# A change to a kernel

A Trainium2 kernel in Tile for eight cores. Each change is traced through the code before it is run; then its result is given, and at the end why.

## The inputs

From the reference program:

~~~python
D_MODEL = 2048
BATCH = 1
SEQ = 512
DEPTH = 1
D_MIX = D_MODEL
D_ATT = D_MIX // 2
D_RNN = D_MIX - D_ATT
N_Q_HEADS = 16
N_KV_GROUPS = 4
HEADS_PER_GROUP = N_Q_HEADS // N_KV_GROUPS
HEAD_DIM = D_ATT // N_Q_HEADS
D_KV = N_KV_GROUPS * HEAD_DIM
CMP_BLOCK = 32
CMP_STRIDE = 16
CMP_HIDDEN = 4 * HEAD_DIM
SEL_BLOCK = 64
SEL_TOP_N = 8
WINDOW = 512
Q_CHUNK = 128
N_BRANCH = 3
RNN_BLOCKS = 8
RNN_BLOCK_DIM = D_RNN // RNN_BLOCKS
CONV_WIDTH = 4
LRU_C = 8.0
D_FF = 4 * D_MODEL
EPS = 1e-6
NEG = -1e30
FORCE_SCORE = 1e9
SPLIT_SIZES = [D_ATT] + [D_KV] * 6 + [N_BRANCH * N_Q_HEADS, D_RNN, D_RNN]
D_IN = sum(SPLIT_SIZES)
SPLIT_POINTS = [int(v) for v in np.cumsum(SPLIT_SIZES)[:-1]]
kernel_name = "hymba_nsa_rglru_sandwich_adaln_block"
_first_inputs = setup_float32
_narrow_inputs = setup_float32
~~~

The reference program's inputs, by name, type and shape, before any split over the cores:

~~~text
x: bfloat16 [1, 512, 2048]
c: bfloat16 [1, 2048]
w_ada: bfloat16 [1, 2048, 12288]
b_ada: bfloat16 [1, 12288]
g_pre_mix: bfloat16 [1, 2048]
g_post_mix: bfloat16 [1, 2048]
g_pre_mlp: bfloat16 [1, 2048]
g_post_mlp: bfloat16 [1, 2048]
w_in: bfloat16 [1, 2048, 4656]
cmp_w1_k: bfloat16 [1, 2048, 256]
cmp_w2_k: bfloat16 [1, 256, 64]
cmp_pe_k: bfloat16 [1, 32, 64]
cmp_w1_v: bfloat16 [1, 2048, 256]
cmp_w2_v: bfloat16 [1, 256, 64]
cmp_pe_v: bfloat16 [1, 32, 64]
conv_w: bfloat16 [1, 4, 1024]
conv_b: bfloat16 [1, 1024]
w_rg_a: bfloat16 [1, 8, 128, 128]
b_rg_a: bfloat16 [1, 1024]
w_rg_x: bfloat16 [1, 8, 128, 128]
b_rg_x: bfloat16 [1, 1024]
lru_lambda: bfloat16 [1, 1024]
g_grp_att: bfloat16 [1, 1024]
g_grp_rnn: bfloat16 [1, 1024]
w_out: bfloat16 [1, 2048, 2048]
w_ff1: bfloat16 [1, 2048, 8192]
w_ff2: bfloat16 [1, 8192, 2048]
~~~

## The kernel

This version passes the check below.

~~~python
from concourse import mybir, bass
bf = mybir.dt.bfloat16
f32 = mybir.dt.float32
f32r = mybir.dt.float32r
ALU = mybir.AluOpType
AF = mybir.ActivationFunctionType
AX = mybir.AxisListType
G8 = [list(range(8))]
EPS = 1e-6
NEG = -1e30
def input_shard_spec():
    return {
        "w_ff1": (None, None, ("core_a", "core_b", "hbm")),
        "w_ff2": (None, ("core_a", "core_b", "hbm"), None),
    }
def kernel(tc, ins, outs):
    nc = tc.nc
    pid = nc.partition_id()
    V, A, PL, PE = nc.vector, nc.scalar, nc.gpsimd, nc.tensor
    loads, small = [], []
    later = lambda o, i: small.append((o, i))
    def load(out, in_, throttle=True):
        inst = nc.sync.dma_start(out=out, in_=in_)
        if throttle:
            if len(loads) >= 4:
                tc.add_manual_dep(
                    inst.ins, loads[-4].ins.name,
                    mybir.DependencyInfo(mybir.DependencyClass.Sync, mybir.DependencyReason.DATA),
                    reason="load window")
            loads.append(inst)
        if small and len(loads) > 12:
            nc.sync.dma_start(out=small[0][0], in_=small[0][1])
            small.pop(0)
        return inst
    with tc.sbuf_pool(name="sb", bufs=1) as sb, tc.sbuf_pool(name="wk", bufs=2) as wk, \
            tc.psum_pool(name="acc", bufs=3) as acc, tc.psum_pool(name="psm", bufs=3) as psm, \
            tc.psum_pool(name="pst", bufs=2) as pst:
        def c8(shape, name, dt=bf):
            return wk.tile(shape, dt, name=name, tag="c8", bufs=5)
        def x16(shape, dt, name, t):
            return wk.tile(shape, dt, name=name, tag="x16" + t, bufs=2)
        def kt2(shape, name, dt=bf):
            return wk.tile(shape, dt, name=name, tag="k2", bufs=6)
        def kt1(name):
            return wk.tile([128, 512], bf, name=name, tag="P", bufs=9)
        sload = lambda o, i: nc.sync.dma_start(out=o, in_=i)
        aload = lambda o, i: nc.scalar.dma_start(out=o, in_=i)
        def load_k(t, src, parts):
            n = 16 // parts
            for b in range(parts):
                load(t[:, b * n:(b + 1) * n], src[:, b * n:(b + 1) * n])
        craw = sb.tile([128, 16], bf, name="craw")
        sload(craw[:], ins["c"][0].rearrange("(p k) -> p k", k=16))
        wada = ins["w_ada"][0].rearrange("(p k) n -> p k n", k=16)
        def load_ada(a):
            t = c8([128, 16, 256], "ada")
            load_k(t, wada[:, :, bass.ds(pid * 256 + a * 2048, 256)], 4)
            return t
        ada = {1: load_ada(1)}
        para = sb.tile([128, 128], bf, name="para")
        bada = ins["b_ada"][0].rearrange("(a n) -> a n", a=6)
        cols = lambda nm: ins[nm][0].rearrange("(k p) -> k p", p=128)
        aload(para[0:6, :], bada[:, bass.ds(pid * 256, 128)])
        aload(para[6:12, :], bada[:, bass.ds(pid * 256 + 128, 128)])
        aload(para[12:28, :], cols("g_pre_mix"))
        parb = sb.tile([128, 128], bf, name="parb")
        for n, nm in enumerate(["g_post_mix", "g_pre_mlp", "g_post_mlp"]):
            later(parb[16 * n:16 * n + 16, :], cols(nm))
        later(parb[48:52, :], ins["conv_w"][0][:, bass.ds(pid * 128, 128)])
        for n, nm in enumerate(["conv_b", "b_rg_a", "b_rg_x", "lru_lambda", "g_grp_att", "g_grp_rnn"]):
            later(parb[52 + n:53 + n, :], ins[nm][:, bass.ds(pid * 128, 128)])
        later(parb[58:74, :], ins["cmp_pe_k"][0].rearrange("(a b) d -> a (b d)", b=2))
        later(parb[74:90, :], ins["cmp_pe_v"][0].rearrange("(a b) d -> a (b d)", b=2))
        xnat = x16([128, 4, 2048], bf, "xnat", "c")
        for i in range(4):
            for h in range(2):
                load(xnat[:, i, h * 1024:(h + 1) * 1024], ins["x"][0][i * 128:(i + 1) * 128, h * 1024:(h + 1) * 1024])
        win = ins["w_in"][0].rearrange("(k p) n -> p k n", p=128)
        wkv = c8([128, 16, 256], "wkv")
        load_k(wkv, win[:, :, bass.ds(pid * 256 + 1024, 256)], 4)
        ada[0] = load_ada(0)
        wxy = c8([128, 2, 16, 128], "wxy")
        load_k(wxy[:, 0], win[:, :, bass.ds(pid * 128 + 2608, 128)], 4)
        wq = wk.tile([128, 16, 128], bf, name="wq", tag="c4", bufs=2)
        load_k(wq, win[:, :, bass.ds(pid * 128, 128)], 4)
        wrg = sb.tile([128, 2, 128], bf, name="wrg")
        sload(wrg[:, 0, :], ins["w_rg_a"][0][bass.ds(pid, 1), :, :].rearrange("o a b -> (o a) b"))
        sload(wrg[:, 1, :], ins["w_rg_x"][0][bass.ds(pid, 1), :, :].rearrange("o a b -> (o a) b"))
        load_k(wxy[:, 1], win[:, :, bass.ds(pid * 128 + 3632, 128)], 4)
        wg = sb.tile([128, 16, 6], bf, name="wg")
        sload(wg[:], win[:, :, bass.ds(pid * 6 + 2560, 6)])
        Wq32 = c8([128, 16, 128], "wq32", f32r)
        ident = sb.tile([128, 128], bf, name="ident")
        PL.memset(ident[:], 0.0)
        PL.affine_select(out=ident[:], in_=ident[:], compare_op=ALU.not_equal, fill=1.0, base=0,
                         pattern=[[-1, 128]], channel_multiplier=1)
        cmask = sb.tile([128, 128], bf, name="cmask")
        cmaskc = sb.tile([128, 4, 32], bf, name="cmaskc")
        rv = sb.tile([128, 1], f32, name="rv")
        ones = sb.tile([128, 128], bf, name="ones")
        V.memset(ones[:], 1.0)
        J = sb.tile([128, 128], f32, name="J")
        onesf = sb.tile([128, 128], f32, name="onesf")
        V.memset(onesf[:], 1.0)
        gsel = sb.tile([128, 6], f32r, name="gsel")
        mhalf = sb.tile([128, 8], f32, name="mhalf")
        V.memset(mhalf[:], -0.5)
        def late_consts():
            PL.memset(cmask[:], 0.0)
            PL.affine_select(out=cmask[:], in_=cmask[:], compare_op=ALU.is_ge, fill=NEG, base=0,
                             pattern=[[-1, 128]], channel_multiplier=1)
            PL.memset(cmaskc[:], 0.0)
            PL.affine_select(out=cmaskc[:], in_=cmaskc[:], compare_op=ALU.is_ge, fill=NEG, base=-31,
                             pattern=[[128, 4], [-16, 32]], channel_multiplier=1)
            PL.memset(rv[:], 1.0)
            PL.affine_select(out=rv[:], in_=rv[:], compare_op=ALU.is_ge, fill=0.0, base=-31,
                             pattern=[[0, 1]], channel_multiplier=1)
            PL.memset(J[:], 0.0)
            for base in range(-112, 128, 16):
                PL.affine_select(out=J[:], in_=J[:], compare_op=ALU.not_equal, fill=1.0, base=base,
                                 pattern=[[-1, 128]], channel_multiplier=1)
            PL.memset(gsel[:].bitcast(f32), 0.0)
            for base in range(0, 128, 32):
                PL.affine_select(out=gsel[:].bitcast(f32), in_=gsel[:].bitcast(f32), compare_op=ALU.not_equal, fill=1.0, base=-base,
                                 pattern=[[-1, 6]], channel_multiplier=1)
        order = tc.manual_schedule(engines={mybir.EngineType.PE, mybir.EngineType.Activation, mybir.EngineType.DVE, mybir.EngineType.Pool})
        order.__enter__()
        cth = sb.tile([128, 16], f32, name="cth")
        A.activation(cth[:], craw[:], AF.Tanh, scale=0.5)
        cact = sb.tile([128, 16], bf, name="cact")
        V.scalar_tensor_tensor(cact[:], cth[:], 1.0, craw[:], ALU.add, ALU.mult)
        xT = [x16([128, 8, 512], f32r, f"xT{h}", "a") for h in range(2)]
        sq4 = sb.tile([128, 4], f32, name="sq4")
        junk = wk.tile([128, 2048], bf, name="junk", tag="c4", bufs=2)
        def xtile(i):
            for h in range(2):
                tp = acc.tile([128, 8, 128], bf, name="tpx", tag="acc") if h else psm.tile([128, 8, 128], bf, name="tpx", tag="S")
                for m in range(8):
                    PE.transpose(tp[:, m, :], xnat[:, i, (h * 8 + m) * 128:(h * 8 + m + 1) * 128], ident[:])
                V.tensor_copy(xT[h][:, 0:5, i * 128:(i + 1) * 128], tp[:, 0:5])
                A.copy(xT[h][:, 5:8, i * 128:(i + 1) * 128], tp[:, 5:8])
        def xk(k):
            return xT[k // 8][:, k % 8, :]
        ppa = pst.tile([128, 128], bf, name="ppa", tag="t")
        PE.transpose(ppa[:, 0:28], para[0:28, :], ident[0:28, 0:28])
        pca = sb.tile([128, 28], f32, name="pca")
        V.tensor_copy(pca[:], ppa[:, 0:28])
        gpm = pca[:, 12:28]
        def modvec(a, out):
            ps = pst.tile([128, 2], f32, name="psada", tag="t")
            for b in range(2):
                for k in range(16):
                    PE.matmul(ps[:, b:b + 1], ada[a][:, k, b * 128:(b + 1) * 128], cact[:, k:k + 1],
                              start=k == 0, stop=k == 15)
            V.scalar_tensor_tensor(out, ps[:], 0.5, pca[:, a:a + 7:6], ALU.mult, ALU.add)
        Wkv32 = x16([128, 16, 256], f32r, "wkv32", "c")
        Wr32 = x16([128, 2, 16, 128], f32r, "wr32", "b")
        kvr = x16([64, 8, 512], f32r, "kvr", "b")
        wg32 = sb.tile([128, 16, 32], f32r, name="wg32")
        PL.memset(wg32[:].bitcast(f32), 0.0)
        mine1 = sb.tile([128, 2], f32, name="mine1")
        mine0 = sb.tile([128, 2], f32, name="mine0")
        sc1 = sb.tile([128, 8, 2], f32, name="sc1")
        sh1 = sb.tile([128, 8, 2], f32, name="sh1")
        a1 = sb.tile([128, 16], f32, name="a1")
        shl = sb.tile([128, 16, 2], bf, name="shl")
        rs4 = sb.tile([128, 4], f32, name="rs4")
        rsb = kt2([128, 512], "rsb", f32)
        bias = sb.tile([128, 6], f32, name="bias")
        V.memset(bias[:, 5:6], 0.0)
        def proj(w, cn=128):
            ps = acc.tile([128, 512], f32, name="pacc", tag="acc")
            for k in range(16):
                PE.matmul(ps[0:cn, :], w(k), xk(k), start=k == 0, stop=k == 15)
            return ps
        def biasvec(w, j, cn=128):
            pb = pst.tile([128, 2], f32, name="pb", tag="t")
            for k in range(16):
                PE.matmul(pb[0:cn, :], w(k), shl[:, k, :], start=k == 0, stop=k == 15)
            V.tensor_reduce(bias[0:cn, j:j + 1], pb[0:cn, :], axis=AX.X, op=ALU.add)
        def rowscaled(ps, cn=128):
            t = kt2([128, 512], "tq", f32)
            V.tensor_tensor(t[0:cn, :], ps[0:cn, :], rsb[0:cn, :], ALU.mult)
            return t
        def wscale(dst, src, both=True):
            for k in range(16):
                if both and k % 8 in (1, 4, 6):
                    A.activation(dst[:, k, :], src[:, k, :], AF.Copy, scale=a1[:, k:k + 1])
                else:
                    V.tensor_scalar(dst[:, k, :], src[:, k, :], a1[:, k:k + 1], None, ALU.mult)
        modvec(1, mine1[:])
        with tc.collective(replica_groups=G8, shared_outs=[sc1[:], sh1[:], kvr[:]], sems=3) as cc:
            inc = cc.remote_dma_broadcast_einops(sc1[:], mine1[:], remote_sem=cc.sems[0], repeat="R p f -> S p R f")
            late_consts()
            cc.wait_inc(cc.sems[0], inc, acquire=[sc1[:]])
            for i in range(3):
                xtile(i)
            V.scalar_tensor_tensor(a1[:], sc1[:].rearrange("p r f -> p (r f)"), 1.0, gpm, ALU.add, ALU.mult)
            xtile(3)
            wscale(Wkv32, wkv, False)
            for i in range(4):
                A.activation(junk[:], xnat[:, i, :], AF.Square, accum_out=sq4[:, i:i + 1])
            ps0 = proj(lambda k: Wkv32[:, k, 0:128])
            modvec(0, mine0[:])
            inc = cc.remote_dma_broadcast_einops(sh1[:], mine0[:], remote_sem=cc.sems[1], repeat="R p f -> S p R f")
            V.tensor_scalar(rs4[:], sq4[:], 1.0 / 2048, EPS, ALU.mult, ALU.add)
            PL.tensor_tensor(rs4[:], rs4[:], mhalf[:, 0:4], ALU.pow)
            cc.wait_inc(cc.sems[1], inc, acquire=[sh1[:]])
            ps1 = proj(lambda k: Wkv32[:, k, 128:256])
            shf = sh1[:].rearrange("p r f -> p (r f)")
            V.tensor_copy(shl[:, :, 0], shf)
            V.tensor_tensor(shl[:, :, 1], shf, shl[:, :, 0], ALU.subtract)
            dgf = kt2([128, 512], "dgf", f32)
            for i in range(4):
                V.tensor_scalar(dgf[:, i * 128:(i + 1) * 128], ident[:], rs4[:, i:i + 1], None, ALU.mult)
            wscale(Wr32[:, 0], wxy[:, 0])
            pR = psm.tile([128, 512], f32, name="S", tag="S")
            for i in range(4):
                PE.matmul(pR[:, i * 128:(i + 1) * 128], onesf[:], dgf[:, i * 128:(i + 1) * 128], start=True, stop=True)
            for half_ in range(2):
                biasvec(lambda k: wkv[:, k, half_ * 128:half_ * 128 + 128], half_)
            V.tensor_copy(rsb[:], pR[:])
            t0 = rowscaled(ps0)
            t1 = rowscaled(ps1)
            kvs = x16([64, 8, 512], f32r, "kvs", "c")
            for half, t in ((0, t0), (1, t1)):
                for g in range(2):
                    s = (half * 2 + g) * 2
                    rows = slice(g * 64, g * 64 + 64)
                    A.activation(kvs[:, s, :], t[rows, :], AF.Identity, bias=bias[rows, half:half + 1])
                    V.tensor_scalar(kvs[:, s + 1, :], t[rows, :], bias[rows, half:half + 1], None, ALU.add)
            inc = cc.remote_dma_broadcast_einops(kvr[:], kvs[:], remote_sem=cc.sems[2], rearrange="R p S f -> S p R f")
            cc.wait_inc(cc.sems[2], inc, acquire=[kvr[:]])
        w1c, w2c = [], []
        for nm in "kv":
            t = c8([128, 16, 256], "w1" + nm)
            load_k(t, ins["cmp_w1_" + nm][0].rearrange("(k p) n -> p k n", p=128), 4)
            w1c.append(t)
            t = sb.tile([128, 2, 64], bf, name="w2" + nm)
            sload(t[:], ins["cmp_w2_" + nm][0].rearrange("(k p) n -> p k n", p=128))
            w2c.append(t)
        ada[2] = load_ada(2)
        xs = sb.tile([128, 2, 512], bf, name="xs")
        xrows = ins["x"][0].rearrange("(i r) c -> r i c", i=4)
        for n in range(8):
            sload(xs[n * 16:n * 16 + 16].rearrange("p h (i c) -> p (h i) c", i=2),
                  xrows[bass.ds(pid * 16, 16), :, n * 256:(n + 1) * 256])
        wscale(Wq32, wq)
        psx = proj(lambda k: Wr32[:, 0, k, :])
        biasvec(lambda k: wxy[:, 0, k, :], 2)
        xp = sb.tile([128, 516], bf, name="xp")
        V.memset(xp[:, 0:4], 0.0)
        t = rowscaled(psx)
        A.activation(xp[:, 4:516], t[:], AF.Identity, bias=bias[:, 2:3])
        ppb = pst.tile([128, 128], bf, name="ppb", tag="t")
        PE.transpose(ppb[:, 0:90], parb[0:90, :], ident[0:90, 0:90])
        pc = sb.tile([128, 90], f32, name="pc")
        V.tensor_copy(pc[:], ppb[:, 0:90])
        gpo, gpl, gpp = (pc[:, 16 * n:16 * n + 16] for n in range(3))
        convw, convb = pc[:, 48:52], pc[:, 52:53]
        lam, gatt, grnn = pc[:, 55:56], pc[:, 56:57], pc[:, 57:58]
        V.tensor_tensor(wg32[:, :, 0:6], wg[:], a1[:].unsqueeze(2).to_broadcast([128, 16, 6]), ALU.mult)
        pebf = sb.tile([128, 32], bf, name="pebf")
        V.tensor_copy(pebf[:], ppb[:, 58:90])
        cdiag = sb.tile([128, 4, 128], bf, name="cdiag")
        for k in range(4):
            V.tensor_scalar(cdiag[:, k, :], ident[:], convw[:, k:k + 1], None, ALU.mult)
        lt = sb.tile([128, 8], f32, name="lt")
        V.tensor_scalar(lt[:, 0:1], lam, -1.0, None, ALU.mult)
        V.tensor_tensor(lt[:, 1:2], lam, lt[:, 0:1], ALU.max)
        A.activation(lt[:, 2:3], lt[:, 1:2], AF.Exp, scale=-1.0)
        A.activation(lt[:, 3:4], lt[:, 2:3], AF.Ln, bias=1.0)
        psq = proj(lambda k: Wq32[:, k, :])
        wscale(Wr32[:, 1], wxy[:, 1])
        V.tensor_scalar(lt[:, 4:5], lt[:, 2:3], 1.0, -1.0, ALU.add, ALU.add)
        V.tensor_scalar(lt[:, 5:6], lt[:, 4:5], 0.0, None, ALU.is_equal)
        V.tensor_tensor(lt[:, 3:4], lt[:, 3:4], lt[:, 5:6], ALU.add)
        V.tensor_tensor(lt[:, 4:5], lt[:, 4:5], lt[:, 5:6], ALU.add)
        V.reciprocal(lt[:, 4:5], lt[:, 4:5])
        V.tensor_tensor(lt[:, 3:4], lt[:, 3:4], lt[:, 4:5], ALU.mult)
        V.tensor_tensor(lt[:, 3:4], lt[:, 3:4], lt[:, 2:3], ALU.mult)
        sp4 = sb.tile([128, 4], f32, name="sp4")
        V.tensor_scalar(lt[:, 6:7], lt[:, 0:1], 0.0, None, ALU.max)
        V.tensor_tensor(lt[:, 6:7], lt[:, 6:7], lt[:, 3:4], ALU.add)
        V.tensor_scalar(sp4[:, 0:1], lt[:, 6:7], 4.0, None, ALU.mult)
        V.tensor_scalar(sp4[:, 1:2], lt[:, 6:7], -4.0, None, ALU.mult)
        V.tensor_scalar(sp4[:, 2:3], lt[:, 6:7], -8.0, None, ALU.mult)
        hb = sb.tile([128, 2], f32, name="hb")
        V.tensor_scalar(hb[:], pc[:, 53:55], 0.5, None, ALU.mult)
        psc = acc.tile([128, 512], f32, name="psc", tag="acc")
        for k in range(4):
            PE.matmul(psc[:], cdiag[:, k, :], xp[:, 1 + k:513 + k], start=k == 0, stop=k == 3)
        xc = kt1("xc")
        V.tensor_scalar(xc[:], psc[:], convb, None, ALU.add)
        KC, VC, KS, VS, KW, VW = range(6)
        kvb = sb.tile([128, 2, 512], bf, name="kvb")
        vsb = sb.tile([64, 2, 512], bf, name="vsb")
        for n, b in enumerate((KC, VC)):
            V.tensor_copy(kvb[0:64, n, :], kvr[:, b, :])
            A.copy(kvb[64:128, n, 0:511], kvr[:, b, 1:512])
        biasvec(lambda k: wq[:, k, :], 4)
        qT = sb.tile([64, 2, 512], f32r, name="qT")
        t = rowscaled(psq)
        for h in range(2):
            V.tensor_scalar(qT[:, h, :], t[h * 64:h * 64 + 64, :], bias[h * 64:h * 64 + 64, 4:5], 0.125, ALU.add, ALU.mult)
        for n, b in enumerate((VS, VW)):
            A.copy(vsb[:, n, :], kvr[:, b, :])
        psg = acc.tile([128, 512], f32, name="pacc", tag="acc")
        def gates(ks):
            for k in ks:
                g = k % 4
                PE.matmul(psg[g * 32:g * 32 + 32, :], wg32[:, k, :], xk(k), start=k < 4, stop=k >= 12,
                          tile_position=(0, g * 32))
        gates(range(10))
        rtb = x16([128, 4096], f32, "rt", "c")
        rt = rtb[:, 0:2560].rearrange("p (a b) -> p a b", a=5)
        tr = []
        for b in range(2):
            ps = acc.tile([128, 512], f32, name="psr", tag="acc")
            PE.matmul(ps[:], wrg[:, b, :], xc[:], start=True, stop=True)
            t = rt[:, b, :]
            A.activation(t, ps[:], AF.Tanh, scale=0.5, bias=hb[:, b:b + 1])
            tr.append(t)
        gates(range(10, 16))
        biasvec(lambda k: wg[:, k, :], 5, 6)
        lth, la, le = rt[:, 2, :], rt[:, 3, :], rt[:, 4, :]
        A.activation(lth, tr[0], AF.Tanh, scale=sp4[:, 0:1], bias=sp4[:, 0:1])
        A.activation(la, tr[0], AF.Exp, scale=sp4[:, 1:2], bias=sp4[:, 1:2])
        A.activation(le, tr[0], AF.Exp, scale=sp4[:, 2:3], bias=sp4[:, 2:3])
        V.scalar_tensor_tensor(le, le, 1.0, lth, ALU.add, ALU.mult)
        A.activation(le, le, AF.Sqrt, scale=0.25)
        V.scalar_tensor_tensor(tr[1], tr[1], 1.0, xc[:], ALU.add, ALU.mult)
        gl = kt2([128, 512], "gl", f32r)
        V.tensor_tensor(gl[:], psg[:], rsb[:], ALU.mult)
        V.tensor_scalar(gl[:], gl[:], bias[:, 5:6], None, ALU.add)
        psy = proj(lambda k: Wr32[:, 1, k, :])
        biasvec(lambda k: wxy[:, 1, k, :], 3)
        ada[4] = load_ada(4)
        ada[3] = load_ada(3)
        mods = sb.tile([128, 8], f32, name="mods")
        MODS = (2, 4, 3, 5)
        def mod(n):
            modvec(MODS[n], mods[:, 2 * n:2 * n + 2])
        ona = sb.tile([128, 4, 128], bf, name="ona")
        ssq = [sb.tile([128, 4], f32, name=f"ssq{H}") for H in range(2)]
        junk = kt2([128, 1024], "junk")
        Pc = [sb.tile([128, 128], bf, name=f"Pc{h}") for h in range(4)]
        for h in range(4):
            PL.memset(Pc[h][:], 0.0)
        nm = sb.tile([128, 4, 6], f32, name="nm")
        sm = sb.tile([128, 4, 6], f32, name="sm")
        gt = sb.tile([128, 4, 6], f32, name="gt")
        UA = [(i, h, br) for i in range(4) for h, br in ((0, 1), (0, 2), (1, 1), (1, 2), (0, 0), (1, 0))]
        UB = [(i, h, br) for i in range(4) for h in range(2) for br in (1, 2, 0)]
        S_, P_, dg_, pt_, ptb_, pso_ = {}, {}, {}, {}, {}, {}
        def st_score(u):
            i, h, br = u
            N = (i + 1) * 128
            S = psm.tile([128, 512], f32, name="S", tag="S")
            kk = kvr[:, (KS, KW)[br - 1], 0:N] if br else kc[:]
            PE.matmul(S[:, 0:N if br else 32], qT[:, h, i * 128:i * 128 + 128], kk, start=True, stop=False)
            if br:
                PE.matmul(S[:, N - 128:N], ident[:], cmask[:], start=False, stop=True)
            else:
                PE.matmul(S[:, 0:31], ident[:], cmaskc[:, i, 0:31], start=False, stop=True)
            S_[u] = S
        def st_max(u):
            i, h, br = u
            n, idx = (i + 1) * 128 if br else 31, h * 3 + br
            V.reduce_max(nm[:, i, idx:idx + 1], S_[u][:, 0:n], axis=AX.X, negate=True)
        def st_exp(u):
            i, h, br = u
            n, idx = (i + 1) * 128 if br else 31, h * 3 + br
            p = kt1("P") if br else Pc[h * 2 + i % 2]
            A.activation(p[:, 0:n], S_[u][:, 0:n], AF.Exp, bias=nm[:, i, idx:idx + 1], accum_out=sm[:, i, idx:idx + 1])
            P_[u] = p
        def st_weights(i):
            V.reciprocal(sm[:, i, :], sm[:, i, :])
            V.tensor_tensor(sm[:, i, :], sm[:, i, :], gt[:, i, :], ALU.mult)
            for u in UB[6 * i:6 * i + 6]:
                _, h, br = u
                dg = wk.tile([128, 128], bf, name="dg", tag="dg", bufs=6)
                (V if i == 3 and br == 1 and h == 0 else PL).tensor_scalar(dg[:], ident[:], sm[:, i, h * 3 + br:h * 3 + br + 1], None, ALU.mult)
                dg_[u] = dg
        def st_pt(u):
            i, h, br = u
            pt = acc.tile([128, 512], f32, name="PT", tag="acc")
            for j in range(i + 1 if br else 1):
                PE.matmul(pt[:, j * 128:j * 128 + 128], P_[u][:, j * 128:j * 128 + 128], dg_[u][:], start=True, stop=True)
            pt_[u] = pt
        def st_copy(u):
            i, h, br = u
            n = (i + 1) * 128 if br else 128
            ptb = wk.tile([128, 512], bf, name="ptb", tag="ptb", bufs=4)
            if br == 1:
                V.tensor_copy(ptb[:, 0:n], pt_[u][:, 0:n])
            else:
                A.copy(ptb[:, 0:n], pt_[u][:, 0:n])
            ptb_[u] = ptb
        def st_pv(u):
            i, h, br = u
            nb = i + 1 if br else 1
            if h == 0 and br == 1:
                pso_[i] = pst.tile([128, 128], f32, name="pso", tag="t")
            for j in range(nb):
                vv = vn[:, br - 1, j, :] if br else vc[:]
                PE.matmul(pso_[i][:, h * 64:h * 64 + 64], ptb_[u][:, j * 128:j * 128 + 128], vv,
                          start=br == 1 and j == 0, stop=br == 0 and j == nb - 1)
            if h == 1 and br == 0:
                V.tensor_copy(ona[:, i, :], pso_[i][:])
                A.activation(junk[:, 0:128], pso_[i][:], AF.Square, accum_out=ssq[i // 2][:, i % 2:i % 2 + 1])
        LAG = 9
        def step(t):
            at = lambda L, n: L[n] if 0 <= n < 24 else None
            b = t - LAG
            for f, L, n in ((st_score, UA, t + 1), (st_pt, UB, b), (st_max, UA, t), (st_exp, UA, t - 1),
                            (st_copy, UB, b - 1), (st_pv, UB, b - 2)):
                u = at(L, n)
                if u is not None:
                    f(u)
            if t >= 8 and (t - 8) % 6 == 0 and (t - 8) // 6 < 4:
                st_weights((t - 8) // 6)
        step(-1)
        step(0)
        pg = pst.tile([128, 4, 6], f32, name="pg", tag="t")
        for i in range(4):
            PE.matmul(pg[:, i, :], gl[:, i * 128:(i + 1) * 128], gsel[:], start=True, stop=True)
        A.activation(gt[:], pg[:], AF.Tanh, scale=0.5)
        V.tensor_scalar(gt[:], gt[:], 0.5, 0.5, ALU.mult, ALU.add)
        for h in range(2):
            V.tensor_scalar(gt[:, 0, 3 * h:3 * h + 1], gt[:, 0, 3 * h:3 * h + 1], rv[:], None, ALU.mult)
        def gelu_in(t, y):
            V.tensor_tensor(t, y, y, ALU.mult)
            V.tensor_scalar(t, t, 0.044715, 1.0, ALU.mult, ALU.add)
            V.tensor_tensor(t, t, y, ALU.mult)
        def gelu_out(out, t, y):
            A.activation(t, t, AF.Tanh, scale=0.7978845608028654)
            V.scalar_tensor_tensor(out, t, 1.0, y, ALU.add, ALU.mult)
        PL.tensor_tensor(le, le, tr[1], ALU.mult)
        yb = kt1("yb")
        t = rowscaled(psy)
        A.activation(yb[:], t[:], AF.Identity, bias=bias[:, 3:4])
        step(1)
        psh = pst.tile([128, 2, 2, 32], f32, name="psh", tag="t")
        psb = pst.tile([128, 4], f32, name="psb", tag="t")
        hid = sb.tile([128, 2, 2, 32], bf, name="hid")
        PL.memset(hid[:], 0.0)
        for n, b in enumerate((KC, VC)):
            for hf in range(2):
                for jj in range(16):
                    PE.matmul(psh[:, n, hf, 0:31], w1c[n][:, jj, hf * 128:(hf + 1) * 128],
                              kvb[:, n, 2 * jj:2 * jj + 481:16], start=jj == 0, stop=jj == 15)
        ge = kt1("ge")
        gelu_in(ge[:], yb[:])
        A.activation(ge[:], ge[:], AF.Tanh, scale=0.7978845608028654)
        hr = tr[0]
        V.tensor_tensor_scan(hr, la, le, 0.0, ALU.mult, ALU.add)
        step(2)
        for n in range(2):
            for hf in range(2):
                for jj in range(16):
                    PE.matmul(psb[:, 2 * n + hf:2 * n + hf + 1], w1c[n][:, jj, hf * 128:(hf + 1) * 128],
                              pebf[:, n * 16 + jj:n * 16 + jj + 1], start=jj == 0, stop=jj == 15)
        bpe = sb.tile([128, 4], f32, name="bpe")
        V.tensor_copy(bpe[:], psb[:])
        V.tensor_tensor(hid[:, :, :, 0:31], psh[:, :, :, 0:31],
                        bpe[:].rearrange("p (a b) -> p a b", a=2).unsqueeze(3).to_broadcast([128, 2, 2, 31]), ALU.add)
        gh = sb.tile([128, 2, 2, 32], bf, name="gh")
        ghf, hidf = (t[:].rearrange("p a b c -> p (a b c)") for t in (gh, hid))
        geh = sb.tile([128, 128], bf, name="geh")
        gelu_in(geh[:], hidf)
        gelu_out(ghf, geh[:], hidf)
        pv = pst.tile([128, 2, 4, 64], bf, name="pv", tag="t")
        for n in range(2):
            for j in range(4):
                PE.transpose(pv[:, n, j, :], vsb[:, n, j * 128:(j + 1) * 128], ident[0:64, 0:64])
        vn = sb.tile([128, 2, 4, 64], bf, name="vn")
        kc = sb.tile([64, 32], f32r, name="kc")
        vc = sb.tile([128, 64], bf, name="vc")
        PL.memset(vc[:], 0.0)
        mod(0)
        mod(1)
        psk = pst.tile([128, 96], f32, name="psk", tag="t")
        for hf in range(2):
            PE.matmul(psk[0:64, 0:32], w2c[0][:, hf, :], gh[:, 0, hf, :], start=hf == 0, stop=hf == 1)
        for hf in range(2):
            PE.matmul(psk[0:32, 32:96], gh[:, 1, hf, :], w2c[1][:, hf, :], start=hf == 0, stop=hf == 1)
        V.tensor_copy(vn[:], pv[:])
        V.tensor_scalar(kc[:], psk[0:64, 0:32], 0.5, None, ALU.mult)
        V.tensor_scalar(vc[0:32, :], psk[0:32, 32:96], 0.5, None, ALU.mult)
        step(3)
        V.scalar_tensor_tensor(ge[:], ge[:], 1.0, yb[:], ALU.add, ALU.mult)
        orn = sb.tile([128, 512], bf, name="orn")
        V.scalar_tensor_tensor(orn[:], ge[:], 0.5, hr, ALU.mult, ALU.mult)
        osq = sb.tile([128, 512], bf, name="osq")
        PL.tensor_tensor(osq[:], orn[:], orn[:], ALU.mult)
        step(4)
        wo = c8([128, 2, 2048], "wo")
        for b in range(4):
            load(wo[:, b // 2, b % 2 * 1024:b % 2 * 1024 + 1024],
                 ins["w_out"][0][bass.ds(pid * 128 + b // 2 * 1024, 128), b % 2 * 1024:b % 2 * 1024 + 1024])
        ada[5] = load_ada(5)
        w1 = [x16([128, 8, 1024], bf, f"w1{h}", "a") for h in range(2)]
        w1v = ins["w_ff1"][0].rearrange("(k p) n -> p k n", p=128)
        for k in range(16):
            load(w1[k // 8][:, k % 8, :], w1v[:, k, :])
        step(5)
        mod(2)
        step(6)
        step(7)
        step(8)
        step(9)
        step(10)
        step(11)
        step(12)
        step(13)
        mod(3)
        for t in range(14, 17):
            step(t)
        modr = sb.tile([128, 8, 8], f32, name="modr")
        with tc.collective(replica_groups=G8, shared_outs=[modr[:]], sems=1) as cc:
            inc = cc.remote_dma_broadcast_einops(modr[:], mods[:], remote_sem=cc.sems[0], repeat="R p f -> S p R f")
            cc.wait_inc(cc.sems[0], inc, acquire=[modr[:]])
        psr = pst.tile([128, 4], f32, name="psrn", tag="t")
        for i in range(4):
            PE.matmul(psr[:, i:i + 1], osq[:, i * 128:(i + 1) * 128], ones[:, 0:1], start=True, stop=True)
        for H in range(2):
            V.tensor_copy(ssq[H][:, 2:4], psr[:, 2 * H:2 * H + 2])
        for t in range(17, 20):
            step(t)
        gt1, sc2, sh2, gt2 = (modr[:, :, 2 * n:2 * n + 2] for n in range(4))
        def rowvec(col, name):
            L = kt2([128, 2, 128], "L")
            V.tensor_copy(L[:].rearrange("p m (n u) -> p m n u", n=8),
                          col.rearrange("p (n m) -> p m n", n=8).unsqueeze(3).to_broadcast([128, 2, 8, 16]))
            out = sb.tile([128, 256], bf, name=name)
            ps = acc.tile([128, 512], f32, name="pacc", tag="acc")
            for m in range(2):
                PE.matmul(ps[:, m * 128:(m + 1) * 128], L[:, m, :], ident[:], start=True, stop=True)
            V.tensor_copy(out[:], ps[:, 0:256])
            return out
        v16 = lambda t: t.rearrange("p (r f) -> p r f", f=2)
        g1c = sb.tile([128, 16], f32, name="g1c")
        V.tensor_tensor(v16(g1c[:]), gt1, v16(gpo), ALU.mult)
        a2 = sb.tile([128, 16], f32, name="a2")
        V.scalar_tensor_tensor(v16(a2[:]), sc2, 1.0, v16(gpl), ALU.add, ALU.mult)
        sh2c = sb.tile([128, 16], f32, name="sh2c")
        V.tensor_copy(v16(sh2c[:]), sh2)
        g2c = sb.tile([128, 16], f32, name="g2c")
        V.tensor_tensor(v16(g2c[:]), gt2, v16(gpp), ALU.mult)
        step(20)
        G1 = rowvec(g1c[:], "G1")
        step(21)
        w2v = ins["w_ff2"][0].rearrange("(k p) n -> p k n", p=128)
        w2 = [x16([128, 4, 2048], bf, f"w2{h}", "b") for h in range(2)]
        for k in range(16):
            load(w2[k // 8][:, k // 2 % 4, k % 2 * 1024:k % 2 * 1024 + 1024], w2v[:, k // 2, k % 2 * 1024:k % 2 * 1024 + 1024])
        oT = sb.tile([128, 2, 512], bf, name="oT")
        AG = "R p f -> S p R f"
        def gnorm_a(H):
            rg = sb.tile([128, 4], f32, name=f"rg{H}")
            V.tensor_reduce(rg[:], ssqa[H][:].rearrange("p r f -> p f r"), axis=AX.X, op=ALU.add)
            V.tensor_scalar(rg[:], rg[:], 1.0 / 1024, EPS, ALU.mult, ALU.add)
            PL.tensor_tensor(rg[:], rg[:], mhalf[:, 0:4], ALU.pow)
            return rg
        def gnorm_b(H, rg):
            gnorm_dg(H, rg)
            gnorm_o(H)
        po_ = {}
        def gnorm_dg(H, rg):
            po_[H] = po = acc.tile([128, 2, 256], f32, name="po", tag="acc")
            for b in range(2):
                for i2 in range(2):
                    dg = wk.tile([128, 128], bf, name="dg", tag="dg", bufs=6)
                    V.tensor_scalar(dg[:], ident[:], rg[:, b * 2 + i2:b * 2 + i2 + 1], None, ALU.mult)
                    PE.matmul(po[:, b, i2 * 128:(i2 + 1) * 128], ones[:] if b else ona[:, 2 * H + i2, :], dg[:],
                              start=True, stop=True)
        def gnorm_o(H):
            po = po_[H]
            cols = slice(H * 256, H * 256 + 256)
            A.activation(oT[:, 0, cols], po[:, 0, :], AF.Copy, scale=gatt)
            V.scalar_tensor_tensor(oT[:, 1, cols], orn[:, cols], grnn, po[:, 1, :], ALU.mult, ALU.mult)
        snd_ = {}
        def evict(i, n, psums, both=False):
            if n == 0:
                snd_[i] = wk.tile([128, 4, 512], bf, name="snd", tag="c4", bufs=2)
            ps = psums(n, i)
            if both:
                V.tensor_copy(snd_[i][:, n, 0:256], ps[:, 0:256])
                A.copy(snd_[i][:, n, 256:512], ps[:, 256:512])
            elif n % 2:
                V.tensor_copy(snd_[i][:, n, :], ps[:])
            else:
                A.copy(snd_[i][:, n, :], ps[:])
        def half(i):
            return slice(i % 2 * 256, i % 2 * 256 + 256)
        def send(cc, sem, i, rcv, n0=0, n1=4):
            return cc.remote_dma_broadcast_einops(rcv[n0 * 32:n1 * 32, :, half(i)],
                                                  snd_[i][:, n0:n1].rearrange("p n (a c) -> p (n a) c", a=2),
                                                  remote_sem=sem, rearrange="R (S u) n c -> S (n u) R c",
                                                  sizes={"S": 8, "u": 16})
        def total(rcv, cols):
            t = acc.tile([128, 512], f32, name="tot", tag="acc")
            n = cols.stop - cols.start
            for r in range(8):
                PE.matmul(t[:, 0:n], ident[:], rcv[:, r, cols], start=r == 0, stop=r == 7)
            return t
        def mixps(n, i):
            ps = acc.tile([128, 512], f32, name="pacc", tag="acc") if n % 2 else psm.tile([128, 512], f32, name="S", tag="S")
            for b in range(2):
                PE.matmul(ps[:], oT[:, b, i * 128:(i + 1) * 128], wo[:, b, n * 512:(n + 1) * 512], start=b == 0, stop=b == 1)
            return ps
        def rms_scale(sq, name, rows=slice(0, 128)):
            pj = pst.tile([128, 1], f32, name="pj", tag="t")
            PE.matmul(pj[:], J[rows, :], sq[rows, :], start=True, stop=True)
            rs = sb.tile([128, 1], f32, name="rs" + name)
            V.tensor_scalar(rs[rows, :], pj[rows, :], 1.0 / 2048, EPS, ALU.mult, ALU.add)
            PL.tensor_tensor(rs[rows, :], rs[rows, :], mhalf[rows, 0:1], ALU.pow)
            return rs
        def rms_sq(src, name, nb):
            sq = sb.tile([128, nb], f32, name="sq" + name)
            for j in range(nb):
                A.activation(kt2([128, 512], "junk")[:, 0:256], src[:, j * 256:j * 256 + 256], AF.Square,
                             accum_out=sq[:, j:j + 1])
            return sq
        def rms_scale(sq, name, nb):
            pj = pst.tile([128, nb], f32, name="pj", tag="t")
            PE.matmul(pj[:], J[:], sq[:], start=True, stop=True)
            rs = sb.tile([128, nb], f32, name="rs" + name)
            V.tensor_scalar(rs[:], pj[:], 1.0 / 2048, EPS, ALU.mult, ALU.add)
            PL.tensor_tensor(rs[:], rs[:], mhalf[:, 0:nb], ALU.pow)
            return rs
        def post_end(tot, G, res, out, rs, nb):
            tm = kt2([128, 512], "tm", f32)
            for j in range(nb):
                c = slice(j * 256, j * 256 + 256)
                V.scalar_tensor_tensor(tm[:, c], tot[:, c], rs[:, j:j + 1], G[:], ALU.mult, ALU.mult)
            V.tensor_tensor(out, tm[:, 0:nb * 256], res, ALU.add)
        def chain_x(H):
            tot = total(rcvm[H], slice(0, 512))
            sq = rms_sq(tot, f"m{H}", 2)
            yield None
            rs = rms_scale(sq, f"pm{H}", 2)
            post_end(tot, G1, xs[:, H, :], x1[:, H, :], rs, 2)
            sq = rms_sq(x1[:, H, :], f"y{H}", 2)
            yield None
            rs = rms_scale(sq, f"y{H}", 2)
            yield None
            xn = kt2([128, 512], "xn")
            for j in range(2):
                c = slice(j * 256, j * 256 + 256)
                V.tensor_scalar(xn[:, c], x1[:, H, c], rs[:, j:j + 1], None, ALU.mult)
            yield None
            tp = pst.tile([128, 4, 128], bf, name="tp", tag="t")
            for j in range(4):
                m, i2 = j // 2, j % 2
                PE.transpose(tp[:, j, :], xn[:, i2 * 256 + m * 128:i2 * 256 + m * 128 + 128], ident[:])
            xt = kt2([128, 512], "xt")
            V.tensor_copy(xt[:], tp[:].rearrange("p a b -> p (a b)"))
            yield xt
        def allgather_h2(cc, sems, h2T, xt):
            return [cc.remote_dma_broadcast_einops(h2T[:, :, p * 256:p * 256 + 256], xt[:, p * 256:p * 256 + 256],
                                                   remote_sem=sems[p], repeat=AG) for p in range(2)]
        def wait_h2(cc, sems, inc, h2T, p):
            cc.wait_inc(sems[p], inc[p], acquire=[h2T[:, :, p * 256:p * 256 + 256]])
        KORD = [n * 2 + m for m in range(2) for n in range(8)]
        def modulate(h2T, h2, p):
            src = h2T.rearrange("p R (m i n u) -> p R m i n u", m=2, i=2, n=8)
            for j, k in enumerate(KORD[8 * p:8 * p + 8]):
                n, m = k // 2, k % 2
                o = h2[:, k, :].rearrange("p (R i u) -> p R i u", R=8, i=2)
                if j % 3 == 1:
                    A.activation(o, src[:, :, m, :, n, :], AF.Identity, scale=a2[:, k:k + 1], bias=sh2c[:, k:k + 1])
                else:
                    V.tensor_scalar(o, src[:, :, m, :, n, :], a2[:, k:k + 1], sh2c[:, k:k + 1], ALU.mult, ALU.add)
        def ff1(H, h2, fs=range(8)):
            for f in fs:
                ps = acc.tile([128, 512], f32, name="pacc", tag="acc") if f % 2 else psm.tile([128, 512], f32, name="S", tag="S")
                for j, k in enumerate(KORD):
                    PE.matmul(ps[:, 0:256], w1[k // 8][:, k % 8, f * 128:(f + 1) * 128], h2[:, k, :], start=j == 0, stop=j == 15)
                r = wk.tile([128, 256], bf, name="relu", tag="relu")
                A.activation(r[:], ps[:, 0:256], AF.Relu)
                rp = r[:].rearrange("p (R i u) -> p i R u", R=8, i=2)
                V.tensor_tensor(aT[:, f, 2 * H:2 * H + 2], rp, rp, ALU.mult)
        def ffps(n, i):
            ps = acc.tile([128, 512], f32, name="pacc", tag="acc")
            for f in range(8):
                PE.matmul(ps[:], aT[:, f, i].rearrange("p R u -> p (R u)"), w2[f // 4][:, f % 4, n * 512:(n + 1) * 512],
                          start=f == 0, stop=f == 7)
            return ps
        x1 = sb.tile([128, 2, 512], f32, name="x1")
        big = rtb[:].bitcast(bf)
        h2Ta = big[:, 0:4096].rearrange("p (R f) -> p R f", R=8)
        h2a = big[:, 4096:8192].rearrange("p (k t) -> p k t", k=16)
        rcvm = [c8([128, 8, 512], f"rcvm{H}") for H in range(2)]
        ssqa = [sb.tile([128, 8, 4], f32, name=f"ssqa{H}") for H in range(2)]
        with tc.collective(replica_groups=G8, shared_outs=[ssqa[0][:], ssqa[1][:], rcvm[0][:], rcvm[1][:], h2Ta], sems=9) as cc:
            sm_ = cc.sems
            def wait_rows(sem, inc, t, i2):
                cc.wait_inc(sem, inc, acquire=[t[:, :, half(i2)]])
            step(22)
            inc = cc.remote_dma_broadcast_einops(ssqa[0][:], ssq[0][:], remote_sem=sm_[0], repeat=AG)
            cc.wait_inc(sm_[0], inc, acquire=[ssqa[0][:]])
            step(23)
            step(24)
            rg0 = gnorm_a(0)
            step(25)
            gnorm_b(0, rg0)
            ia = []
            for i in range(2):
                for n in range(4):
                    if n == 3 and i == 1:
                        ip = send(cc, sm_[8], 1, rcvm[0], 0, 3)
                    evict(i, n, mixps)
                ia.append(send(cc, sm_[2 + i], i, rcvm[0], 3 * i))
                step(26 + i)
            for t in range(28, 24 + LAG + 2):
                step(t)
            inc = cc.remote_dma_broadcast_einops(ssqa[1][:], ssq[1][:], remote_sem=sm_[1], repeat=AG)
            cc.wait_inc(sm_[8], ip, acquire=[rcvm[0][0:96, :, half(1)]])
            wait_rows(sm_[2], ia[0], rcvm[0], 0)
            cc.wait_inc(sm_[3], ia[1], acquire=[rcvm[0][96:128, :, half(1)]])
            chain = chain_x(0)
            next(chain)
            next(chain)
            cc.wait_inc(sm_[1], inc, acquire=[ssqa[1][:]])
            rg1 = gnorm_a(1)
            next(chain)
            gnorm_dg(1, rg1)
            next(chain)
            xt = next(chain)
            gnorm_o(1)
            ih = allgather_h2(cc, sm_[6:8], h2Ta, xt)
            for n in range(4):
                evict(2, n, mixps)
            ib = [send(cc, sm_[4], 2, rcvm[1])]
            wait_h2(cc, sm_[6:8], ih, h2Ta, 0)
            modulate(h2Ta, h2a, 0)
            for n in range(4):
                evict(3, n, mixps)
            wait_h2(cc, sm_[6:8], ih, h2Ta, 1)
            ib.append(send(cc, sm_[5], 3, rcvm[1]))
            modulate(h2Ta, h2a, 1)
            for i in range(2):
                wait_rows(sm_[4 + i], ib[i], rcvm[1], i)
            aT = c8([128, 8, 4, 8, 16], "aT")
            ff1(0, h2a, range(0, 2))
            chain = chain_x(1)
            xt = None
            next(chain)
            ff1(0, h2a, range(2, 3))
            next(chain)
            ff1(0, h2a, range(3, 5))
            next(chain)
            next(chain)
            ff1(0, h2a, range(5, 6))
            xt = next(chain)
            G2 = rowvec(g2c[:], "G2")
            ff1(0, h2a, range(6, 7))
        big = x16([128, 2, 4096], bf, "h2b", "c")
        h2Tb = big[:, 0, :].rearrange("p (R f) -> p R f", R=8)
        h2b = big[:, 1, :].rearrange("p (k t) -> p k t", k=16)
        rcvf = [c8([128, 8, 512], f"rcvf{H}") for H in range(2)]
        fin = [c8([128, 2, 8, 256], f"fin{H}") for H in range(2)]
        with tc.collective(replica_groups=G8, shared_outs=[h2Tb, rcvf[0][:], rcvf[1][:], fin[0][:], fin[1][:]], sems=11) as cc:
            sm_ = cc.sems
            ih = allgather_h2(cc, sm_[8:10], h2Tb, xt)
            wait_h2(cc, sm_[8:10], ih, h2Tb, 0)
            modulate(h2Tb, h2b, 0)
            ff1(0, h2a, range(7, 8))
            wait_h2(cc, sm_[8:10], ih, h2Tb, 1)
            modulate(h2Tb, h2b, 1)
            ff1(1, h2b)
            inf = {}
            ft = {}
            def finish_a(i):
                H = i // 2
                if i == 3:
                    cc.wait_inc(sm_[10], ifp[0], acquire=[rcvf[1][0:96, :, half(3)]])
                    cc.wait_inc(sm_[3], ifs[3], acquire=[rcvf[1][96:128, :, half(3)]])
                else:
                    cc.wait_inc(sm_[i], ifs[i], acquire=[rcvf[H][:, :, half(i)]])
                tot = total(rcvf[H], half(i))
                ft[i] = tot, rms_sq(tot, f"f{i}", 1)
            def finish_b(i):
                H = i // 2
                tot, sq = ft[i]
                rs = rms_scale(sq, f"f{i}", 1)
                yo = kt2([128, 256], "yo")
                post_end(tot, G2, x1[:, H, half(i)], yo[:], rs, 1)
                return yo
            def finish_c(i, yo):
                H = i // 2
                inf[i] = cc.remote_dma_broadcast_einops(fin[H][:, i % 2], yo[:], remote_sem=sm_[4 + i],
                                                        repeat="R (n u) c -> S (R u) n c", sizes={"n": 8, "u": 16})
            def store(i):
                H = i // 2
                cc.wait_inc(sm_[4 + i], inf[i], acquire=[fin[H][:, i % 2]])
                nc.sync.dma_start(out=outs[0][0][i * 128:(i + 1) * 128, :],
                                  in_=fin[H][:, i % 2].rearrange("p n c -> p (n c)"))
            ifs, ifp = {}, []
            for i in range(4):
                for n in range(2):
                    evict(i, n, ffps)
                if i:
                    finish_a(i - 1)
                evict(i, 2, ffps)
                if i == 3:
                    ifp.append(send(cc, sm_[10], 3, rcvf[1], 0, 3))
                if i:
                    yo = finish_b(i - 1)
                if 0 < i < 3:
                    finish_c(i - 1, yo)
                evict(i, 3, ffps, i == 3)
                ifs[i] = send(cc, sm_[i], i, rcvf[i // 2], 3 if i == 3 else 0)
                if i == 3:
                    finish_c(2, yo)
                if i:
                    store(i - 1)
            finish_a(3)
            finish_c(3, finish_b(3))
            store(3)
        order.__exit__(None, None, None)
~~~

## The check

Each version is built for the chip and then run in the instruction-level simulator with its race detector on. The run must end, and the outputs must be finite and agree with the reference within bounds. A version can fail by a data race, a semaphore race, a deadlock, NaN or inf, wrong values, a read of memory that it has not written, or a refusal by the build. The simulator fills memory that was never written with NaN and refuses most reads of bytes that still belong to an earlier tile. Tile gives a tile its slot at its first write; tiles of one tag take their slots in the order in which the code first writes them, while other ready work may be reordered; a deadlock over slots is found when the kernel is built.

## Change 1, to the kernel above

~~~diff
--- before.py
+++ after.py
@@ -156,8 +156,8 @@
         Wkv32 = x16([128, 16, 256], f32r, "wkv32", "c")
         Wr32 = x16([128, 2, 16, 128], f32r, "wr32", "b")
         kvr = x16([64, 8, 512], f32r, "kvr", "b")
-        wg32 = sb.tile([128, 16, 32], f32r, name="wg32")
-        PL.memset(wg32[:].bitcast(f32), 0.0)
+        wgf = sb.tile([128, 16, 6], f32, name="wgf")
+        wgs = sb.tile([128, 16, 12], bf, name="wgs")
         mine1 = sb.tile([128, 2], f32, name="mine1")
         mine0 = sb.tile([128, 2], f32, name="mine0")
         sc1 = sb.tile([128, 8, 2], f32, name="sc1")
@@ -259,7 +259,9 @@
         gpo, gpl, gpp = (pc[:, 16 * n:16 * n + 16] for n in range(3))
         convw, convb = pc[:, 48:52], pc[:, 52:53]
         lam, gatt, grnn = pc[:, 55:56], pc[:, 56:57], pc[:, 57:58]
-        V.tensor_tensor(wg32[:, :, 0:6], wg[:], a1[:].unsqueeze(2).to_broadcast([128, 16, 6]), ALU.mult)
+        V.tensor_tensor(wgf[:], wg[:], a1[:].unsqueeze(2).to_broadcast([128, 16, 6]), ALU.mult)
+        V.tensor_copy(wgs[:, :, 0:6], wgf[:])
+        V.tensor_tensor(wgs[:, :, 6:12], wgf[:], wgs[:, :, 0:6], ALU.subtract)
         pebf = sb.tile([128, 32], bf, name="pebf")
         V.tensor_copy(pebf[:], ppb[:, 58:90])
         cdiag = sb.tile([128, 4, 128], bf, name="cdiag")
@@ -305,13 +307,11 @@
             V.tensor_scalar(qT[:, h, :], t[h * 64:h * 64 + 64, :], bias[h * 64:h * 64 + 64, 4:5], 0.125, ALU.add, ALU.mult)
         for n, b in enumerate((VS, VW)):
             A.copy(vsb[:, n, :], kvr[:, b, :])
-        psg = acc.tile([128, 512], f32, name="pacc", tag="acc")
-        def gates(ks):
+        psy = acc.tile([128, 512], f32, name="pacc", tag="acc")
+        def yproj(ks):
             for k in ks:
-                g = k % 4
-                PE.matmul(psg[g * 32:g * 32 + 32, :], wg32[:, k, :], xk(k), start=k < 4, stop=k >= 12,
-                          tile_position=(0, g * 32))
-        gates(range(10))
+                PE.matmul(psy[:], Wr32[:, 1, k, :], xk(k), start=k == 0, stop=k == 15)
+        yproj(range(8))
         rtb = x16([128, 4096], f32, "rt", "c")
         rt = rtb[:, 0:2560].rearrange("p (a b) -> p a b", a=5)
         tr = []
@@ -321,8 +321,7 @@
             t = rt[:, b, :]
             A.activation(t, ps[:], AF.Tanh, scale=0.5, bias=hb[:, b:b + 1])
             tr.append(t)
-        gates(range(10, 16))
-        biasvec(lambda k: wg[:, k, :], 5, 6)
+        yproj(range(8, 16))
         lth, la, le = rt[:, 2, :], rt[:, 3, :], rt[:, 4, :]
         A.activation(lth, tr[0], AF.Tanh, scale=sp4[:, 0:1], bias=sp4[:, 0:1])
         A.activation(la, tr[0], AF.Exp, scale=sp4[:, 1:2], bias=sp4[:, 1:2])
@@ -330,10 +329,6 @@
         V.scalar_tensor_tensor(le, le, 1.0, lth, ALU.add, ALU.mult)
         A.activation(le, le, AF.Sqrt, scale=0.25)
         V.scalar_tensor_tensor(tr[1], tr[1], 1.0, xc[:], ALU.add, ALU.mult)
-        gl = kt2([128, 512], "gl", f32r)
-        V.tensor_tensor(gl[:], psg[:], rsb[:], ALU.mult)
-        V.tensor_scalar(gl[:], gl[:], bias[:, 5:6], None, ALU.add)
-        psy = proj(lambda k: Wr32[:, 1, k, :])
         biasvec(lambda k: wxy[:, 1, k, :], 3)
         ada[4] = load_ada(4)
         ada[3] = load_ada(3)
@@ -420,12 +415,30 @@
                     f(u)
             if t >= 8 and (t - 8) % 6 == 0 and (t - 8) // 6 < 4:
                 st_weights((t - 8) // 6)
-        step(-1)
-        step(0)
-        pg = pst.tile([128, 4, 6], f32, name="pg", tag="t")
+        psh = pst.tile([128, 2, 2, 32], f32, name="psh", tag="t")
+        psb = pst.tile([128, 4], f32, name="psb", tag="t")
+        hid = sb.tile([128, 2, 2, 32], bf, name="hid")
+        PL.memset(hid[:], 0.0)
+        for n, b in enumerate((KC, VC)):
+            for hf in range(2):
+                for jj in range(16):
+                    PE.matmul(psh[:, n, hf, 0:31], w1c[n][:, jj, hf * 128:(hf + 1) * 128],
+                              kvb[:, n, 2 * jj:2 * jj + 481:16], start=jj == 0, stop=jj == 15)
+        pg = pst.tile([128, 5, 12], f32, name="pg", tag="t")
         for i in range(4):
-            PE.matmul(pg[:, i, :], gl[:, i * 128:(i + 1) * 128], gsel[:], start=True, stop=True)
-        A.activation(gt[:], pg[:], AF.Tanh, scale=0.5)
+            for k in range(16):
+                xb = xT[k // 8][:, k % 8, :].bitcast(bf).rearrange("p (t two) -> p t two", two=2)
+                PE.matmul(pg[:, i, :], xb[:, i * 128:(i + 1) * 128, 1], wgs[:, k, :], start=k == 0, stop=k == 15)
+        for k in range(16):
+            for j in range(2):
+                PE.matmul(pg[:, 4, 0:6], shl[:, k, j:j + 1].to_broadcast([128, 128]), wg[:, k, :],
+                          start=k == 0 and j == 0, stop=k == 15 and j == 1)
+        gl = sb.tile([128, 5, 12], f32, name="gl")
+        V.tensor_copy(gl[:], pg[:])
+        V.tensor_tensor(gt[:], gl[:, 0:4, 0:6], gl[:, 0:4, 6:12], ALU.add)
+        for i in range(4):
+            V.scalar_tensor_tensor(gt[:, i, :], gt[:, i, :], rs4[:, i:i + 1], gl[:, 4, 0:6], ALU.mult, ALU.add)
+        A.activation(gt[:], gt[:], AF.Tanh, scale=0.5)
         V.tensor_scalar(gt[:], gt[:], 0.5, 0.5, ALU.mult, ALU.add)
         for h in range(2):
             V.tensor_scalar(gt[:, 0, 3 * h:3 * h + 1], gt[:, 0, 3 * h:3 * h + 1], rv[:], None, ALU.mult)
@@ -436,26 +449,6 @@
         def gelu_out(out, t, y):
             A.activation(t, t, AF.Tanh, scale=0.7978845608028654)
             V.scalar_tensor_tensor(out, t, 1.0, y, ALU.add, ALU.mult)
-        PL.tensor_tensor(le, le, tr[1], ALU.mult)
-        yb = kt1("yb")
-        t = rowscaled(psy)
-        A.activation(yb[:], t[:], AF.Identity, bias=bias[:, 3:4])
-        step(1)
-        psh = pst.tile([128, 2, 2, 32], f32, name="psh", tag="t")
-        psb = pst.tile([128, 4], f32, name="psb", tag="t")
-        hid = sb.tile([128, 2, 2, 32], bf, name="hid")
-        PL.memset(hid[:], 0.0)
-        for n, b in enumerate((KC, VC)):
-            for hf in range(2):
-                for jj in range(16):
-                    PE.matmul(psh[:, n, hf, 0:31], w1c[n][:, jj, hf * 128:(hf + 1) * 128],
-                              kvb[:, n, 2 * jj:2 * jj + 481:16], start=jj == 0, stop=jj == 15)
-        ge = kt1("ge")
-        gelu_in(ge[:], yb[:])
-        A.activation(ge[:], ge[:], AF.Tanh, scale=0.7978845608028654)
-        hr = tr[0]
-        V.tensor_tensor_scan(hr, la, le, 0.0, ALU.mult, ALU.add)
-        step(2)
         for n in range(2):
             for hf in range(2):
                 for jj in range(16):
@@ -488,6 +481,19 @@
         V.tensor_copy(vn[:], pv[:])
         V.tensor_scalar(kc[:], psk[0:64, 0:32], 0.5, None, ALU.mult)
         V.tensor_scalar(vc[0:32, :], psk[0:32, 32:96], 0.5, None, ALU.mult)
+        PL.tensor_tensor(le, le, tr[1], ALU.mult)
+        step(-1)
+        step(0)
+        step(1)
+        yb = kt1("yb")
+        t = rowscaled(psy)
+        A.activation(yb[:], t[:], AF.Identity, bias=bias[:, 3:4])
+        step(2)
+        ge = kt1("ge")
+        gelu_in(ge[:], yb[:])
+        A.activation(ge[:], ge[:], AF.Tanh, scale=0.7978845608028654)
+        hr = tr[0]
+        V.tensor_tensor_scan(hr, la, le, 0.0, ALU.mult, ALU.add)
         step(3)
         V.scalar_tensor_tensor(ge[:], ge[:], 1.0, yb[:], ALU.add, ALU.mult)
         orn = sb.tile([128, 512], bf, name="orn")
~~~

### Trace

1. The hunks, in order:
 - `wg32` and its memset go; `wgf` (f32 [128,16,6]) and `wgs` (bf16 [128,16,12]) arrive in `sb`.
 - The one multiply into `wg32` becomes three DVE writes into `wgf` and `wgs`.
 - `psg`/`gates` become `psy`/`yproj` on `acc` tag "acc".
 - `biasvec(..., 5, 6)`, the old `gl` and the late `proj` for `psy` go.
 - `psh`, `psb` and `hid` move ahead of the first steps; `pg` (`pst`, tag "t") becomes [128,5,12], fed from `xT` and `shl`; a new f32 `gl` holds its copy, and `gt` is built from that.
 - `le`, `yb`, `ge`, the scan and `step(-1)` to `step(2)` move behind the compression MLP.

2. Weights. `wgf` is written whole (16×6); `wgs[:, :, 0:6]` by `V.tensor_copy(wgs[:, :, 0:6], wgf[:])`, and `6:12` by the subtract. All 12 columns of all 16 k exist before `pg`. `a1` and `wg` are written earlier. The high and low parts sum to nearly the f32 weight, so precision is kept.

3. Is the bf16 view of `xT` right? `xT` is copied from bf16 transposes of bf16 `xnat`, so each f32 word carries its value in its upper two bytes. Index 1 of the pair is at byte 2, the upper half in little-endian order. For i=0 the stationary operand is elements 1, 3, ..., 255; for i=3, tokens 384 to 511. The start is 2-byte aligned, which the Trainium skill's SBUF page accepts for bf16. Each operand is [128,128] against [128,12], output [128,12]; both are bf16. This closes on the exactness of x.

4. Slots of "acc" (3). `psy` is first written at `yproj(range(8))` and read at `rowscaled(psy)` after `step(1)`. The two `psr` tiles take the other two slots and are freed by Tanh. `st_pt` begins at b=0, that is t=9, so no PT tile competes while `psy` lives. The k sequence 0..7, 8..15 has start at 0 and stop at 15, and the matmuls between them go to another tile's bank. No cycle.

5. Slots of "t" (2). First writes run `psh`, `pg`, `psb`, `pv`, and then the `psada` tiles and `psk`. `psh` holds one slot until the `hid` add, which needs `psb`. `psb` needs the slot of `pg`, freed by `V.tensor_copy(gl[:], pg[:])`. That copy waits only on the `pg` matmuls, earlier on PE, and sits on DVE before `bpe`. So `psb` gets its slot, the `hid` add runs, and `pv` gets the other. No cycle.

6. Order of the moved steps. `step(2)` scores UA index 3, a br=1/2 unit. Index 4, (0,0,0), is scored in `step(3)`, after `kc` is written. `gt` is needed by `st_weights(0)` at t=8. `le` is complete after Sqrt, before `PL.tensor_tensor(le, le, tr[1], ALU.mult)`, and the scan follows that. `yb` and `ge` precede `step(3)`'s followers. The removed `gl` scaling by `rsb` is replaced by `rs4[:, i:i+1]`, whose partition is the token within block i, the right layout for `pg[:, i, :]`. Correct so far.

7. Accumulation in `pg`. Groups i=0..3 each run 16 matmuls, one after another, then group 4 runs 32. By the Trainium skill's PSUM page a first matmul clears written-bits across the bank but leaves data. Earlier groups are complete when that happens, so their sums stay. Group 4's broadcast `shl[:, k, j:j+1].to_broadcast([128, 128])` gives every token row the same shift·weight sum, with start only at k=0, j=0 and stop at k=15, j=1. Values are right.

8. Which columns of `pg` are written? Flat column is 12·i + c. Groups 0..3 write `pg[:, i, :]`: 0-11, 12-23, 24-35, 36-47. Group 4 writes `pg[:, 4, 0:6]`: 48-53. Columns 54-59, bytes 216 to 239 of each partition, get no write from any line under this tile.

9. Does any line read columns 54-59? `V.tensor_copy(gl[:], pg[:])` takes all 5×12 = 60 columns. So the copy reads 6 columns × 128 partitions that `pg` never wrote. Earlier owners of a "t" slot include `psada` and `pb` of 2 f32 columns, `ppa` written in 28 bf16 columns (56 bytes) and `ppb` in 90 (180 bytes); the `psh` columns lie in the slot `psh` still holds. Nothing under any name wrote bytes 216-239 there, and even if it had, they would belong to an earlier tile.

10. Could the read be harmless? `gl[:, 4, 6:12]` is used by nothing: later lines take `gl[:, 0:4, 0:6]`, `gl[:, 0:4, 6:12]` and `gl[:, 4, 0:6]`. No wrong value reaches `gt`. The rule of the check, however, is on the read itself: memory not written by the kernel, or bytes of an earlier tile. No memset of `pg` exists to cover it.

11. Remaining places. `hid` is memset before its 31-column add, and `gsel` is merely unused. `gt` is written whole by the add over [128,4,6], then scaled per i. The scalar `rs4[:, i:i+1]` is a legal [128,1] operand. `pg` rows hold 60 f32, inside one 2 KiB bank.

12. Weighing. Orders, slots and arithmetic hold; the only fault is the copy of columns 54-59 of `pg`, met on every schedule, because no line writes them. It comes before anything could turn NaN in a used value, since the stale part of `gl` is not consumed. The forecast is a refused read of unwritten PSUM at `V.tensor_copy(gl[:], pg[:])`.

Verdict before the run: it reads memory that it has not written, or goes out of bounds (chance of passing: 6 in 100).

### Result

The version read memory that it had not written, or went out of bounds.

~~~text
concourse.bass_interp.WorkerFailure: Worker process crashed during simulation: 1 (exit code 1), 2 (exit code 1), 3 (exit code 1), 4 (exit code 1), 5 (exit code 1), 6 (exit code 1), 7 (exit code 1), 8 (exit code 1)
Worker 1 raised RuntimeError: Attempt to read data for psum tensor pg_924 (id: 29) accessed memory that's partially uninitialized
(The other workers' errors are in this exception's `raised`, and on stderr.)
~~~

## Trying a fix

Steps 8 and 9 found it: the message's `pg_924` is `pg`, and "partially uninitialized" is its columns 54-59, taken by `V.tensor_copy(gl[:], pg[:])`. The repair must copy only the 54 written columns, since nothing reads `gl[:, 4, 6:12]`.

~~~diff
--- before.py
+++ after.py
@@ -435,5 +435,6 @@
                           start=k == 0 and j == 0, stop=k == 15 and j == 1)
         gl = sb.tile([128, 5, 12], f32, name="gl")
-        V.tensor_copy(gl[:], pg[:])
+        V.tensor_copy(gl[:, 0:4, :], pg[:, 0:4, :])
+        V.tensor_copy(gl[:, 4, 0:6], pg[:, 4, 0:6])
         V.tensor_tensor(gt[:], gl[:, 0:4, 0:6], gl[:, 0:4, 6:12], ALU.add)
         for i in range(4):
~~~

The two copies read 48 and 6 columns, all written by the five groups, and later lines read only those 54 of `gl`. Both stand on DVE before the copy into `bpe`, so `psb` still gets the slot of `pg` and no cycle arises. No space is added. The remaining risk is a fault in the moved steps or the gate values that the refused read hid; the order and arithmetic recount cleanly, so passing is likely. Chance of passing: 90 in 100.

The patched version passed the check.

The pass confirms that the read of `pg` was the fault, and that order, slots and gate values hold in the simulator; the patched version was not run on a chip. The patch cures the fault: columns 54-59 are no longer read. It gives up no overlap and no part of the change, at the price of one more DVE copy. A memset of `pg[:, 4, 6:12]` ahead of the copy would be another place to mend; it was not tried.

## Why change 1 failed

The rule that decides the case is the check's own: a DVE copy must read only memory that the kernel has written under the tile it reads, whether or not a later line uses the value. Before the change `pg` was `[128, 4, 6]` and its four matmuls filled all of it, so reading it whole was safe. The fifth row, half as wide in use as the others, ended that.

On a chip the copied leftovers would land in `gl[:, 4, 6:12]`, which no later line reads. The code therefore settles that only the checker objects to this read; the chip run itself was not run.

The trace in hindsight. The forecast was right. Steps 8 and 9 decided it and hold. Step 5 is inexact in two places, and neither bears on the verdict. It leaves out the `pb` tile of `biasvec(lambda k: wxy[:, 1, k, :], 3)`, which precedes `psh`; that `psb` follows `pg` holds. It also ties `pv` to the slot of `psh`, but `V.tensor_copy(bpe[:], psb[:])` stands before the `hid` add, so the slot of `psb` can be free for `pv` first. The pass of the patched version settles the doubts on slots, precision and the bf16 view for the simulator.

To carry over. When a change packs groups of different widths into one PSUM tile, compare the columns each matmul writes with the columns the evacuating copy reads; in this check, even leftovers that nothing uses later make the read fail.
